# Half-array tiling of the attention score matmuls and probability transposes, with a reordered layer-0 memory attention

A Trainium2 kernel in Tile, reviewed for correctness before it was run.

## The reference

~~~python
import jax, jax.numpy as jnp
from jax import lax
import numpy as np
D_MODEL = 1024
BATCH = 1
SEQ = 512
DEPTH = 2
CHUNK = 64
N_A_LAYERS = DEPTH // 2
N_B_LAYERS = DEPTH - N_A_LAYERS
HEAD_DIM = 64
N_MIX_HEADS = (3 * D_MODEL // 4) // HEAD_DIM
D_MIX = N_MIX_HEADS * HEAD_DIM
N_MEM_HEADS = 4
D_MEMQ = D_MODEL - D_MIX
N_MEM = 256
LORA_W = 64
LORA_A = 64
LORA_V = 32
LORA_G = 128
LN_X_EPS = 64e-5
RMS_EPS = 1e-6
LEFT_CHUNKS = 8
BAND = (LEFT_CHUNKS + 1) * CHUNK
PAD_LEN = LEFT_CHUNKS * CHUNK
REL_CLIP = 256
REL_TABLE = CHUNK + REL_CLIP
D_FF = 256 * ((8 * D_MODEL // 3 + 255) // 256)
CONV_W = 3
kernel_name = 'hybrid_rwkv7_chunkattn_yoco_mem'
def rms_norm(x, g):
    xf = x.astype(jnp.float32)
    y = xf * lax.rsqrt(jnp.mean(xf * xf, axis=-1, keepdims=True) + RMS_EPS)
    return (y * g.astype(jnp.float32)).astype(x.dtype)
def token_shift(x):
    return jnp.pad(x[:, :-1], ((0, 0), (1, 0), (0, 0)))
def wkv7_scan(r, w, k, v, a, b):
    bsz, _, nh, hd = r.shape
    xs = tuple(jnp.swapaxes(t, 0, 1) for t in (r, w, k, v, a, b))
    def step(state, inp):
        r_t, w_t, k_t, v_t, a_t, b_t = inp
        sa = jnp.einsum('bhvk,bhk->bhv', state, a_t)
        state = (state * w_t[:, :, None, :] + sa[..., None] * b_t[:, :, None, :]
                 + v_t[..., None] * k_t[:, :, None, :])
        return state, jnp.einsum('bhvk,bhk->bhv', state, r_t)
    s0 = jnp.zeros((bsz, nh, hd, hd), jnp.float32)
    _, ys = lax.scan(step, s0, xs)
    return jnp.swapaxes(ys, 0, 1)
def rwkv7_time_mix(h, p_rkv, mu_rkv, mu_x, w0, w1, w2, a0, a1, a2, g1, g2,
                   k_k, k_a, r_k, lnx_w, lnx_b, v_first, v_res):
    bsz, seq, _ = h.shape
    f32 = jnp.float32
    dh = token_shift(h) - h
    xw = h + dh * mu_x[0]
    xa = h + dh * mu_x[1]
    xg = h + dh * mu_x[2]
    p_r, p_k, p_v = jnp.split(p_rkv, 3, axis=-1)
    r = p_r + (token_shift(p_r) - p_r) * mu_rkv[0]
    k = p_k + (token_shift(p_k) - p_k) * mu_rkv[1]
    v = p_v + (token_shift(p_v) - p_v) * mu_rkv[2]
    if v_res is None:
        v_first = v
    else:
        mu_v, v0, v1, v2 = v_res
        xv = h + dh * mu_v
        v = v + (v_first - v) * jax.nn.sigmoid(v0 + (xv @ v1) @ v2)
    w_log = (-jax.nn.softplus(-(w0 + jnp.tanh(xw @ w1) @ w2)) - 0.5).astype(f32)
    decay = jnp.exp(-jnp.exp(w_log))
    a = jax.nn.sigmoid(a0 + (xa @ a1) @ a2).astype(f32)
    g = jax.nn.sigmoid(xg @ g1) @ g2
    def heads(t):
        return t.astype(f32).reshape(bsz, seq, N_MIX_HEADS, HEAD_DIM)
    def per_head(p):
        return p.astype(f32).reshape(N_MIX_HEADS, HEAD_DIM)
    r_h, k_h, v_h, w_h, a_h = heads(r), heads(k), heads(v), heads(decay), heads(a)
    kk = k_h * per_head(k_k)
    kk = kk / jnp.maximum(jnp.sqrt(jnp.sum(kk * kk, axis=-1, keepdims=True)), 1e-12)
    k_h = k_h * (1.0 + (a_h - 1.0) * per_head(k_a))
    y = wkv7_scan(r_h, w_h, k_h, v_h, -kk, kk * a_h)
    mean = jnp.mean(y, axis=-1, keepdims=True)
    var = jnp.mean(jnp.square(y - mean), axis=-1, keepdims=True)
    y = (y - mean) * lax.rsqrt(var + LN_X_EPS) * per_head(lnx_w) + per_head(lnx_b)
    y = y + jnp.sum(r_h * k_h * r_k.astype(f32), axis=-1, keepdims=True) * v_h
    out = y.reshape(bsz, seq, D_MIX).astype(h.dtype) * g
    return out, v_first
def rel_bias_band(table):
    i = jnp.arange(CHUNK)[:, None]
    j = jnp.arange(BAND)[None, :]
    dist = i + PAD_LEN - j
    idx = jnp.clip(dist, -(CHUNK - 1), REL_CLIP) + (CHUNK - 1)
    return table[:, idx].astype(jnp.float32)
def chunk_attention(q, k_pad, v_pad, bias):
    bsz, nh, seq, hd = q.shape
    n_chunks = seq // CHUNK
    scale = HEAD_DIM ** -0.5
    neg = jnp.finfo(jnp.float32).min
    def one_chunk(c):
        start = c * CHUNK
        qc = lax.dynamic_slice_in_dim(q, start, CHUNK, axis=2)
        kc = lax.dynamic_slice_in_dim(k_pad, start, BAND, axis=2)
        vc = lax.dynamic_slice_in_dim(v_pad, start, BAND, axis=2)
        s = jnp.einsum('bhqd,bhkd->bhqk', qc, kc).astype(jnp.float32) * scale + bias
        kpos = start - PAD_LEN + jnp.arange(BAND)
        s = jnp.where(kpos >= 0, s, neg)
        p = jax.nn.softmax(s, axis=-1).astype(vc.dtype)
        return jnp.einsum('bhqk,bhkd->bhqd', p, vc)
    o = lax.map(one_chunk, jnp.arange(n_chunks))
    return o.transpose(1, 0, 3, 2, 4).reshape(bsz, seq, nh * hd)
def memory_attention(q_mem, mem_n, w_mem_kv):
    bsz, seq, _ = q_mem.shape
    k_m, v_m = jnp.split(mem_n @ w_mem_kv, 2, axis=-1)
    q = q_mem.reshape(bsz, seq, N_MEM_HEADS, HEAD_DIM)
    k = k_m.reshape(bsz, -1, N_MEM_HEADS, HEAD_DIM)
    v = v_m.reshape(bsz, -1, N_MEM_HEADS, HEAD_DIM)
    s = jnp.einsum('bshd,bmhd->bhsm', q, k).astype(jnp.float32) * HEAD_DIM ** -0.5
    p = jax.nn.softmax(s, axis=-1).astype(v.dtype)
    return jnp.einsum('bhsm,bmhd->bshd', p, v).reshape(bsz, seq, D_MEMQ)
def conv_glu(h, w_in, conv_w, conv_b, w_out):
    seq = h.shape[1]
    gate, val = jnp.split(h @ w_in, 2, axis=-1)
    gp = jnp.pad(gate, ((0, 0), (CONV_W - 1, 0), (0, 0)))
    conv = conv_b + sum(conv_w[j] * gp[:, j:j + seq] for j in range(CONV_W))
    return (jax.nn.gelu(conv, approximate=False) * val) @ w_out
def setup_inputs(seed: int = 0) -> dict:
    key = jax.random.key(seed)
    ks = iter(jax.random.split(key, 48))
    f32 = jnp.float32
    D = D_MODEL
    NA, NB = N_A_LAYERS, N_B_LAYERS
    NV = max(NA - 1, 0)
    def nrm(shape, scale):
        return jax.random.normal(next(ks), shape, f32) * scale
    def gain(shape):
        return 1.0 + nrm(shape, 0.02)
    def unif(shape):
        return jax.random.uniform(next(ks), shape, f32)
    n = jnp.arange(D_MIX, dtype=f32) / (D_MIX - 1)
    w0_base = -6.5 + 5.0 * n ** 0.85
    return {
        'x': nrm((BATCH, SEQ, D), 1.0),
        'mem': nrm((BATCH, N_MEM, D), 1.0),
        'mem_norm': gain((D,)),
        'ln1': gain((DEPTH, D)),
        'ln2': gain((DEPTH, D)),
        'w_out': nrm((DEPTH, D, D), D ** -0.5),
        'w_mem_kv': nrm((DEPTH, D, 2 * D_MEMQ), D ** -0.5),
        'ffn_in': nrm((DEPTH, D, 2 * D_FF), D ** -0.5),
        'ffn_conv': nrm((DEPTH, CONV_W, D_FF), CONV_W ** -0.5),
        'ffn_conv_b': nrm((DEPTH, D_FF), 0.02),
        'ffn_out': nrm((DEPTH, D_FF, D), D_FF ** -0.5),
        'a_w_in': nrm((NA, D, 3 * D_MIX + D_MEMQ), D ** -0.5),
        'a_mu_rkv': unif((NA, 3, D_MIX)),
        'a_mu_x': unif((NA, 3, D)),
        'a_w0': w0_base[None, :] + nrm((NA, D_MIX), 0.1),
        'a_w1': nrm((NA, D, LORA_W), D ** -0.5),
        'a_w2': nrm((NA, LORA_W, D_MIX), 0.1 * LORA_W ** -0.5),
        'a_a0': nrm((NA, D_MIX), 0.1),
        'a_a1': nrm((NA, D, LORA_A), D ** -0.5),
        'a_a2': nrm((NA, LORA_A, D_MIX), 0.1 * LORA_A ** -0.5),
        'a_g1': nrm((NA, D, LORA_G), D ** -0.5),
        'a_g2': nrm((NA, LORA_G, D_MIX), LORA_G ** -0.5),
        'a_k_k': 0.85 + nrm((NA, D_MIX), 0.02),
        'a_k_a': gain((NA, D_MIX)),
        'a_r_k': nrm((NA, N_MIX_HEADS, HEAD_DIM), 0.1),
        'a_lnx_w': gain((NA, D_MIX)),
        'a_lnx_b': nrm((NA, D_MIX), 0.02),
        'a_mu_v': unif((NV, D)),
        'a_v0': 1.0 + nrm((NV, D_MIX), 0.1),
        'a_v1': nrm((NV, D, LORA_V), D ** -0.5),
        'a_v2': nrm((NV, LORA_V, D_MIX), 0.1 * LORA_V ** -0.5),
        'ln_kv': gain((D,)),
        'w_kv': nrm((D, 2 * D_MIX), D ** -0.5),
        'b_w_in': nrm((NB, D, D_MIX + D_MEMQ), D ** -0.5),
        'b_rel': nrm((NB, N_MIX_HEADS, REL_TABLE), 0.2),
        'ln_f': gain((D,)),
    }
def reference(x, mem, mem_norm, ln1, ln2, w_out, w_mem_kv, ffn_in, ffn_conv, ffn_conv_b,
              ffn_out, a_w_in, a_mu_rkv, a_mu_x, a_w0, a_w1, a_w2, a_a0, a_a1, a_a2,
              a_g1, a_g2, a_k_k, a_k_a, a_r_k, a_lnx_w, a_lnx_b, a_mu_v, a_v0, a_v1, a_v2,
              ln_kv, w_kv, b_w_in, b_rel, ln_f):
    bsz, seq, _ = x.shape
    mem_n = rms_norm(mem, mem_norm)
    v_first = None
    k_pad = v_pad = None
    for layer in range(DEPTH):
        if layer < N_A_LAYERS:
            i = layer
            h = rms_norm(x, ln1[layer])
            p = h @ a_w_in[i]
            v_res = None if i == 0 else (a_mu_v[i - 1], a_v0[i - 1], a_v1[i - 1], a_v2[i - 1])
            mix, v_first = rwkv7_time_mix(
                h, p[..., :3 * D_MIX], a_mu_rkv[i], a_mu_x[i], a_w0[i], a_w1[i], a_w2[i],
                a_a0[i], a_a1[i], a_a2[i], a_g1[i], a_g2[i], a_k_k[i], a_k_a[i], a_r_k[i],
                a_lnx_w[i], a_lnx_b[i], v_first, v_res)
            q_mem = p[..., 3 * D_MIX:]
        else:
            j = layer - N_A_LAYERS
            if j == 0:
                k_s, v_s = jnp.split(rms_norm(x, ln_kv) @ w_kv, 2, axis=-1)
                def to_band(t):
                    t = t.reshape(bsz, seq, N_MIX_HEADS, HEAD_DIM).transpose(0, 2, 1, 3)
                    return jnp.pad(t, ((0, 0), (0, 0), (PAD_LEN, 0), (0, 0)))
                k_pad, v_pad = to_band(k_s), to_band(v_s)
            h = rms_norm(x, ln1[layer])
            p = h @ b_w_in[j]
            q = p[..., :D_MIX].reshape(bsz, seq, N_MIX_HEADS, HEAD_DIM).transpose(0, 2, 1, 3)
            mix = chunk_attention(q, k_pad, v_pad, rel_bias_band(b_rel[j]))
            q_mem = p[..., D_MIX:]
        mo = memory_attention(q_mem, mem_n, w_mem_kv[layer])
        x = x + jnp.concatenate([mix, mo], axis=-1) @ w_out[layer]
        x = x + conv_glu(rms_norm(x, ln2[layer]), ffn_in[layer], ffn_conv[layer],
                         ffn_conv_b[layer], ffn_out[layer])
    return rms_norm(x, ln_f)
_drawn_inputs = setup_inputs
def setup_inputs(seed=0):
    import zlib
    import numpy as np
    out = dict(_drawn_inputs(seed))
    spreads = {}
    factors = {'mem_norm': 8.0,
     'ln1': 3.005,
     'ln2': 2.725,
     'ffn_conv_b': 3.866,
     'a_w1': 8.0,
     'a_w2': 8.0,
     'a_k_k': 25.558,
     'a_k_a': 5.244,
     'a_lnx_w': 5.522,
     'a_lnx_b': 13.948,
     'ln_kv': 8.0,
     'b_rel': 3.491,
     'ln_f': 8.642}
    for name, (base, spread) in spreads.items():
        noise = np.random.default_rng([zlib.crc32(name.encode()), seed]).standard_normal(out[name].shape)
        drawn = base * np.exp(spread * noise) if base else spread * noise
        out[name] = __import__('jax').numpy.asarray(drawn.astype(out[name].dtype))
    for name, factor in factors.items():
        out[name] = (out[name] * factor).astype(out[name].dtype)
    return out
~~~

## The kernel before

This version passed the check below.

Parts that the change does not touch are left out, as marked.

~~~python
import math
from contextlib import ExitStack
import numpy as np
import concourse.bass as bass
import concourse.tile as tile
from concourse import mybir
from concourse._compat import with_exitstack
F32 = mybir.dt.float32
F32R = mybir.dt.float32r
AF = mybir.ActivationFunctionType
ALU = mybir.AluOpType
AX = mybir.AxisListType
I32 = mybir.dt.int32
PSUM = bass.MemoryType.PSUM
P = 128
S = 512
KD = 8
NPAIR = 6
NFF = 22
NMEM = 256
NCH = 8
RMS_EPS = 1e-6
LN_X_EPS = 64e-5
WIDE_K, WIDE_Y = (2, 3), (1, 2)
RS_K = 0.7232077432987396
RS_B, RS_C = -0.653698263378653, 0.8934251408618696
RS_D, RS_E = -3.069160394934084, 2.756275598910502
_VEC = [
# ... lines 29 to 37 left out
VOFF = {}
# ... lines 39 to 42 left out
NVEC = _o
_CST = [("ident", 128), ("ones_d", 2), ("blk1", 128), ("blkc", 128), ("hs1", 2), ("hsm", 2),
        ("m1", 128), ("i64", 64), ("x0", 128)]
COFF = {}
# ... lines 47 to 50 left out
NCST = _o
# ... lines 52 to 73 left out
def weave(gens, tc=None):
    live = [[g[0], float(g[1]), 0.0, 0.0, g[2] if len(g) > 2 else 0, None] for g in gens]
    now = 0.0
    while live:
# ... lines 78 to 90 left out
        if callable(y):
            e[5] = y
            continue
        cost, wait = y if isinstance(y, tuple) else (y, 0)
        now += cost
        e[2] += cost
        e[3] = now + wait
W_AT = {"whi": 0, "wlo": 32}
W_NARROW = 16
APART = range(2, 20, 2)
@with_exitstack
def trunk_kernel(ctx, tc, A, out):
    nc = tc.nc
    PE, V, SC, GP = nc.tensor, nc.vector, nc.scalar, nc.gpsimd
    cp = ctx.enter_context(tc.tile_pool(name="cp", bufs=1))
    wp = ctx.enter_context(tc.tile_pool(name="wp", bufs=3))
    dp = ctx.enter_context(tc.tile_pool(name="dp", bufs=1, space=bass.MemoryType.DRAM))
    turns, held = {"whi": 0, "wlo": 0}, set()
    def wtile(name, dt=F32R, tag=None, at=None, slot=None):
# ... lines 110 to 118 left out
        t = wp.tile([P, 1056], dt, name=name, tag=tag or name, bufs=1 if name in turns else 2)
        return t[:, at:at + 1024]
    banks = {}
    def open_banks(stack, **n):
        for k, b in n.items():
            banks[k] = stack.enter_context(tc.tile_pool(name="ps" + k, bufs=b, space=PSUM))
    open_banks(ctx, D=2)
    cst = cp.tile([P, NCST], F32, name="cst")
    vec = cp.tile([P, NVEC + 28], F32, name="vec")[:, :NVEC]
    r1h = cp.tile([P, KD, S], F32R, name="r1h", tag="r1h")
    r1l = cp.tile([P, KD, S], F32R, name="r1l", tag="r1l")
    acc = cp.tile([P, S], F32, name="acc")
    rho = cp.tile([P, S], F32, name="rho")
    rc = cp.tile([P, 12], F32, name="rc")[:, :4]
# ... lines 133 to 137 left out
    def ps_d(shape=(P, S)):
        return banks["D"].tile(list(shape), F32, name="psd", tag="psd")
    def ps_s(shape=(P, S)):
        return banks["S"].tile(list(shape), F32, name="pss", tag="pss")
    def ps_l(shape=(P, S)):
        return banks["L"].tile(list(shape), F32, name="psl", tag="psl")
    def ps_f():
        return banks["F"].tile([P, S], F32, name="psf", tag="psf")
    def ups():
        return ps_s((P, 8, 64))
    def open_tmp(stack, n):
        banks["tmp"] = stack.enter_context(tc.tile_pool(name="ep", bufs=n))
    def tmp(dt=F32, shape=(P, S)):
        return banks["tmp"].tile(list(shape), dt, name="tmp", tag="tmp")
    lo_on = [0]
    raw_at = [None]
    def split_w(raw, n, src=None, pin=lambda i: i, first=False, hold=False, at=None):
        hi = wtile("whi", at=at)
        lo = wtile("wlo", at=at)
# ... lines 157 to 169 left out
    def raw_w(src, n=1024):
        raw = wtile("wraw", F32)
        raw_at[0] = nc.sync.dma_start(raw[:, :n], src)
        return raw[:, :n]
    def load_w(src, n=1024, lo=None, at=None):
        return split_w(raw_w(src, n), n, src if (lo_on[0] if lo is None else lo) else None, at=at)
    def mm3(ps, wh, wl, ah, al, start, stop):
# ... lines 177 to 180 left out
    KO = [0, 2, 4, 6, 1, 3, 5, 7]
# ... lines 182 to 206 left out
    def rsqrt_small(pool, a, n, r=None):
        if r is None:
            r = pool.tile([P, 8], F32, name="rsq", tag="rsq")
        y, q, u = (pool.tile([P, 8], F32, name="rsq" + x, tag="rsq" + x) for x in "yqu")
# ... lines 211 to 219 left out
    def rsqrt_steps(pool, a, n):
        r = pool.tile([P, 8], F32, name="rsq", tag="rsq")
        q = pool.tile([P, 8], F32, name="rsq2", tag="rsq2")
# ... lines 223 to 241 left out
    na, nr = (cp.tile([P, 8], F32, name=n_) for n_ in ("na", "nr"))
    def norm_steps(acc_, rho_, n=4, rc_=None, tied=False, apart=False, into=(None, None), root=None):
        if tied:
            yield 0, 3000
        ps = ps_s()
        with behind_dense() if tied else ExitStack():
            for t in range(n):
                PE.matmul(ps[:, 2 * t:2 * t + 2], acc_[:, t * P:(t + 1) * P], C("ones_d"), start=True, stop=True)
        a = into[0] or cp.tile([P, 8], F32, name="rha", tag="rha")
        V.tensor_scalar(a[:, :n], ps[:, 0:2 * n:2], RMS_EPS, None, op0=ALU.add)
        r = root(cp, a[:, :n], n) if root else rsqrt_small(cp, a[:, :n], n, into[1])
        if rc_ is not None:
            V.tensor_copy(rc_[:, :n], r[:, :n])
# ... lines 255 to 257 left out
        if apart:
            yield 0
        pt = ps_s()
        for t in range(n):
            PE.transpose(pt[:, t * P:(t + 1) * P], bc[:, t * P:(t + 1) * P], C("ident"))
        SC.copy(rho_, pt[:, :n * P])
        yield n * 110
    def norm_rho(*args):
        run(norm_steps(*args))
    def mem_attention(l, score, cost, dst, pr_tile, pt_tile):
        prs, pts = {}, {}
        def rows(f, hh):
            st = cp.tile([P, 16], F32, name="mst", tag="mst", bufs=2)
            for q2 in range(2):
                pp_ = prs[f, hh, q2] = pr_tile(hh, q2)
                ps = ps_s()
                for qq in range(2):
                    score(ps[:, qq * 256:(qq + 1) * 256], f, hh, slice((q2 * 2 + qq) * P, (q2 * 2 + qq + 1) * P))
                yield cost
                V.tensor_reduce(st[:, q2 * 2:q2 * 2 + 2], ps[:].rearrange("p (a b) -> p a b", a=2),
                                axis=AX.X, op=ALU.max, negate=True)
                for qq in range(2):
                    qt = q2 * 2 + qq
                    SC.activation(pp_[:, qq * 256:(qq + 1) * 256], ps[:, qq * 256:(qq + 1) * 256], AF.Exp,
                          bias=st[:, qt:qt + 1], accum_out=st[:, 4 + qt:5 + qt])
                V.reciprocal(st[:, 8 + q2 * 2:10 + q2 * 2], st[:, 4 + q2 * 2:6 + q2 * 2])
                for qq in range(2):
                    qt = q2 * 2 + qq
                    V.tensor_scalar(pp_[:, qq * 256:(qq + 1) * 256], pp_[:, qq * 256:(qq + 1) * 256],
                                    st[:, 8 + qt:9 + qt], None, op0=ALU.mult)
        def turn(f, hh):
            for kt in range(2):
                ps = ps_s()
                for qt in range(4):
                    o = (qt % 2) * 256 + kt * P
                    PE.transpose(ps[:, qt * P:(qt + 1) * P], prs[f, hh, qt // 2][:, o:o + P], C("ident"))
                yield 430
                t_ = pts[f, hh, kt] = pt_tile(f, hh, kt)
                SC.copy(t_, ps[:])
        def values(f):
            pso = ps_s()
            for kt in range(2):
                for hh in range(2):
                    hs = slice(hh * 64, hh * 64 + 64)
                    PE.matmul(pso[hs, :], vm[l][:, kt, (f * 2 + hh) * 64:(f * 2 + hh + 1) * 64], pts[f, hh, kt],
                              start=kt == 0, stop=kt == 1)
            yield 1720
            dst(f, pso)
        for f in range(2):
            for hh in range(2):
                yield from rows(f, hh)
                n = f * 2 + hh
                if n > 0:
                    yield from turn((n - 1) // 2, (n - 1) % 2)
                if n == 2:
                    yield from values(0)
        yield from turn(1, 1)
        yield from values(1)
    def mem_cost(score):
        return 2 * (2 * (2 * score + 2 * 430) + 1720)
    def out_ahead(l, act, order, n, pre):
        for m in range(n):
            w = load_w(A["w_out"][l, m])
            ps = ps_d()
            pre.append((w, ps))
            yield from dense(ps[:], [(w, K8)], act, order=order, stop=False)
    def out_proj(l, act, taken, xT, order, pre=(), done=()):
        for m in range(KD):
            if m < len(pre):
                w, ps = pre[m]
                run(dense(ps[:], [(w, K8)], act, order=[k for k in order if k not in done], start=False))
# ... lines 329 to 335 left out
    def ffn(l, hp, U, T, new_x, xT, after=None, tokens=None):
        (Uh, Ul), (Th, Tl) = U, T
        gain = f"ln2_{l}"
        sp = hp.tile([P, 7, S], F32, name="sp", tag="sp")
        hid32 = {j: sp[:, j] for j in range(7)}
        XU = lambda o, h: [tuple(t[:, 2 * k + o, h * 256:h * 256 + 256] for t in (Uh, Ul)) for k in range(4)]
        XT = lambda i: [tuple(t[:, 2 * k + i // 2, i % 2 * 256:i % 2 * 256 + 256] for t in (Th, Tl)) for k in range(4)]
        def prod(ps, w, x, late=False):
            (wh, wl), o, *ol = w
            ol = ol[0] if ol else o
            for ks in ((0, 1, 2), (3,)) if late else (range(4),):
                for k in ks:
                    for n in range(2):
                        PE.matmul(ps, wh[:, o + k * P:o + k * P + P], x[k][n], start=k == n == 0, stop=False)
                for k in ks:
                    PE.matmul(ps, wl[:, ol + k * P:ol + k * P + P], x[k][0], start=False, stop=k == 3)
        pinned = [True]
        def keep(ins):
            return tc.keep_in_program_order(ins) if pinned[0] else ins
        h1, h2 = slice(0, 256), slice(256, 512)
        G1, S2, G2, V2, S3, S1, V1 = range(7)
        S4 = V1
        class Seven:
            def __init__(self, j):
                self.j, self.slot, self.apart = j, 1 + j % 2, j in APART
            def load(self):
                self.raw = hp.tile([P, 7, S], F32, name="raw", tag="raw", bufs=2)
# ... lines 363 to 368 left out
            def rest_apart(self):
                self.lows = [tmp(F32R) for _ in range(2)]
                for n, low in enumerate(self.lows):
                    SC.activation(low[:], self.raw[:, G2 + n], AF.Copy, scale=-1.0)
                    GP.dma_start(low[:], self.second[:, n], accum_op=ALU.add)
            def rest(self):
                self.low = wtile("wlv", tag="wraw", at=W_NARROW)
                keep(SC.activation(self.low[:], self.pair(G2), AF.Copy, scale=-1.0))
                GP.dma_start(self.low[:].rearrange("p (a s) -> p a s", a=2), self.second, accum_op=ALU.add)
            def rest1(self):
                self.slot = 1 + self.j % 2
                self.low1 = wtile("wlo", at=W_NARROW, slot=self.slot)
                keep(SC.activation(self.low1[:, :S], self.raw[:, G1], AF.Copy, scale=-1.0))
                GP.dma_start(self.low1[:, :S], A["ffn_in"][l, self.j, 0][:, 0:S], accum_op=ALU.add)
# ... lines 383 to 544 left out
        BLOCK = {"g1": 0, "v1": 1, "g2": 2, "v2": 3}
# ... lines 546 to 562 left out
        def chunk(raw, c, spare=False):
# ... lines 564 to 572 left out
            return hi, lo, n
        def rows(pss, act, k0, ch, first, last):
            hi, lo, n = ch
            for t, ps in pss:
# ... lines 577 to 581 left out
            for t, ps in pss:
                ts = slice(t * P, t * P + P)
                for i in range(n):
                    PE.matmul(ps[:], act[0][:, k0 + i, ts], lo[:, i * S:i * S + S], start=False, stop=bool(last) and t in last and i == n - 1)
        def seventh(pss, raw, act, first=True, last=True, read=None, side=()):
            pss, side = list(enumerate(pss)), iter(side)
            if read is None:
# ... lines 589 to 593 left out
            for p in pss:
# ... lines 595 to 597 left out
                read(p[0])
        def plain(pss, half, cs, new, ends=(), order=(0, 1, 2, 3), side=(), at=None):
            side = iter(side)
            for c in cs:
# ... lines 602 to 607 left out
        def out_by_seven():
            raw, rs = (hp.tile([P, 7, S], F32, name="raw", tag="raw", bufs=2) for _ in range(2))
# ... lines 610 to 678 left out
            sl = hp.tile([P, 7, S], F32R, name="sl", tag="raw", bufs=2)
# ... lines 680 to 759 left out
    HS = (top, bot)
# ... lines 761 to 763 left out
    lp = actx.enter_context(tc.tile_pool(name="lp", bufs=1))
    kmT0 = lp.tile([P, 2, NMEM], F32, name="kmT0")
    vm0 = lp.tile([P, 2, 256], F32, name="vm0")
    vm = {0: vm0}
    kv1 = dp.tile([2, P, 2, 256], F32, name="kv1", tag="kv1")
    gsh = lp.tile([P, S], F32R, name="gsh")
    gsl = lp.tile([P, S], F32R, name="gsl")
    zw = lp.tile([P, S], F32R, name="zw")
    E = lp.tile([P, NCH, 65], F32, name="E")
    Tt3 = lp.tile([P, 3, NCH, 64], F32, name="Tt3")
    Tts = [Tt3[:, n_] for n_ in range(3)]
    om = lp.tile([P, 18], F32, name="om")
    blk1 = lp.tile([P, P], F32R, name="blk1")
    zs = lp.tile([P, S], F32R, name="zs")
    kneg = lp.tile([P, 6], F32, name="kneg")
    oka, kah = (lp.tile([P, 6], F32, name=n_) for n_ in ("oka", "kah"))
    aw0h = lp.tile([P, 12], F32, name="aw0h")
    Xs = [lp.tile([P, 8, 16], F32, name="Xs" + "ab"[n_]) for n_ in range(2)]
    kp = actx.enter_context(tc.tile_pool(name="kp", bufs=1))
    def kt_(name, shape=(P, S), bufs=None, dt=F32):
        if bufs is None:
            return kp.tile(list(shape), dt, name=name, tag=name)
        return kp.tile(list(shape), dt, name=name, tag=name, bufs=bufs)
# ... lines 787 to 819 left out
    mrc = lp.tile([P, 4], F32, name="mrc")
# ... lines 821 to 846 left out
    with tc.issue_after(last_x[0].ins), tc.issue_after(last_x[1].ins):
# ... lines 848 to 864 left out
        for X in Xs:
            V.tensor_copy(X[:, :, 0], C("x0").rearrange("p (m i) -> p m i", i=16)[:, :, 0])
    for t_ in Tts:
        for h in range(2):
            GP.memset(t_[h * 64 + 32:h * 64 + 64, :, 0:32], 0.0)
    def lora_pair(idx, w, wm):
        pa, pb = ps_l(), ps_l()
# ... lines 872 to 890 left out
    def mem_kv():
        norm = norm_steps(macc[:, :NMEM], macc[:, NMEM:], 2, mrc, True, False, (None, None), rsqrt_steps)
        yield next(norm)
        yield next(norm)[0]
        for l in range(2):
            km, vm_ = (kmT0, vm0) if l == 0 else (tmp(F32, (P, 2, 256)) for _ in range(2))
            for f in range(2):
                w = load_w(A["w_memk"][l, f])
                ps = ps_l()
                yield from dense(ps[:, :NMEM], [(w, K8)], pair_of(mh, ml))
                yield from norm
                V.tensor_tensor(km[:, f], ps[:, :NMEM], macc[:, NMEM:], op=ALU.mult)
            ps = [ps_l(), ps_l()]
            for u in range(2):
                wh, wl = load_w(A["w_memv"][l, u])
                for j in range(4):
                    k = u * 4 + j
                    for t in range(2):
                        ws = slice(j * 256, (j + 1) * 256)
                        ts = slice(t * P, (t + 1) * P)
                        pt = ps[t][:, :256]
                        PE.matmul(pt, mh[:, k, ts], wh[:, ws], start=k == 0, stop=False)
                        PE.matmul(pt, ml[:, k, ts], wh[:, ws], start=False, stop=False)
                        PE.matmul(pt, mh[:, k, ts], wl[:, ws], start=False, stop=k == 7)
                    yield 650
            for t in range(2):
                SC.activation(vm_[:, t], ps[t][:, :256], AF.Copy, scale=mrc[:, t:t + 1])
            if l:
                nc.sync.dma_start(kv1[0], km)
                nc.sync.dma_start(kv1[1], vm_)
    MEMKV_COST = 2 * (16 * 648 + 8 * 650) + 600
    def c3(ap):
        return ap.rearrange("p (c t) -> p c t", c=NCH)
    I64 = COFF["i64"][0]
    def head_rsqrt(sq, sel, fix, bank, tied=False):
        ps = bank()
        with behind_dense() if tied else ExitStack():
            for t in range(4):
                PE.matmul(ps[:, 2 * t:2 * t + 2], sq[:, t * P:(t + 1) * P], C(sel), start=True, stop=True)
        a = kt_("hra", (P, 8), bufs=2)
        fix(a[:], ps[:, 0:8])
# ... lines 932 to 936 left out
        for t in range(4):
            PE.transpose(pt[:, t * P:(t + 1) * P], bc[:, t * P:(t + 1) * P], C("ident"))
        yield pt
    rsc = lp.tile([P, 3], F32, name="rsc")
    for n_, v_ in enumerate((RS_B / 2, RS_D / 2, LN_X_EPS)):
        GP.memset(rsc[:, n_:n_ + 1], v_)
    def head_wide(src, fix, bank, tied=False):
# ... lines 944 to 961 left out
    U = [(c, h, HS[h], HS[1 - h]) for c in range(NCH) for h in range(2)]
    MC = 16 * 80
    d2s = [dp.tile([2, 8, 2, 4, NCH, 32], F32, name="d2" + "ab"[n_], tag="d2" + "ab"[n_]) for n_ in range(2)]
    def prepare(i, T):
# ... lines 966 to 969 left out
        for h in range(2):
            nc.sync.dma_start(wa[HS[h]], A["wa2"][i].rearrange("p (a f) -> p a f", a=2))
        wah = kt_("wah", (P, 2, P), dt=F32R)
        wal = kt_("wal", (P, 2, P), dt=F32R)
        split_to(wah[:], wal[:], wa[:])
        pz = ps_s()
        pa = ps_s()
        PE.matmul(pz[:], wah[:, 0], zw[:], start=True, stop=False)
        PE.matmul(pa[:], wah[:, 1], zs[:], start=True, stop=False)
# ... lines 979 to 1000 left out
        KB = kt_("KB", (P, NCH, 3, 64), bufs=2)
        AR = kt_("AR", (P, NCH, 2, 64), bufs=2)
# ... lines 1003 to 1013 left out
        def keys():
# ... lines 1015 to 1038 left out
            d1 = dp.tile([2, 4, NCH, 16, 16], F32, name="d1", tag="d1", bufs=2)
# ... lines 1040 to 1109 left out
    PREP_COST = 24 * 648 + 860 + 700 + 430 + MC + 430
    def front(i, T, nxt=None):
        v, KB, AR, Tt, Lc, Tc = c3(T["v"][:]), T["KB"], T["AR"], T["Tt"], T["Lc"], T["Tc"]
        ML = kt_("ML", (P, 2, NCH, 192), bufs=2)
# ... lines 1114 to 1126 left out
        VT = kt_("VT", (P, 3, NCH, 64), bufs=2)
# ... lines 1128 to 1172 left out
        Y = kt_("Y", (P, NCH, 16))
# ... lines 1174 to 1193 left out
    FRONT_COST = 2 * 1000 + 1000 + 3 * 800
# ... lines 1195 to 1197 left out
    def other_tiles():
# ... lines 1199 to 1203 left out
        return part(0, 64), mq, part(512, 32), part(768, 32), g[:, 0], g[:, 1], ps_d
    def back(i, T, dst, tiles=own_tiles, go=None):
        Rq, dE, bon, ML, VT, Tt = (T[n] for n in ("Rq", "dE", "bon", "ML", "VT", "Tt"))
        W, MQ, X5, Tl, g2h, g2l, bank = tiles()
# ... lines 1208 to 1299 left out
    BACK_COST = 2 * 650 + 2 * MC + 4 * 1100 + 1700 + 6 * 150 + 7 * 150 + 700 + 1080
    mixd = dp.tile([4, P, S], F32, name="mixd", tag="mixd")
# ... lines 1302 to 1307 left out
    def q_mem(src, act, qm):
        for f in range(2):
            w = load_w(src(f))
            ps = ps_d()
            yield from dense(ps[:], [(w, K8)], act)
            V.scalar_tensor_tensor(qm[f], ps[:], 0.125, rho[:], op0=ALU.mult, op1=ALU.mult)
    def dst_mem(f, pso):
        SC.copy(r1h[:, 6 + f], pso[:])
        V.tensor_tensor(r1l[:, 6 + f], pso[:], r1h[:, 6 + f], op=ALU.subtract)
    def flush_mix():
        for m in range(4):
            t_ = tmp()
            with tc.issue_after(Ts[NPAIR - 1]["sent"].ins):
                nc.sync.dma_start(t_[:], mixd[m])
            split_to(r1h[:, m], r1l[:, m], t_[:])
            yield 1
    def chain(*gs_):
        for g in gs_:
            yield from g
    def lora_one():
        with tc.issue_after(norm_at[0].ins):
            *_, lw_ = lora_split(1, lora_load(1))
        yield from lora_pair(1, *lw_)
        held.clear()
    lora0 = lora_pair(0, *lw)
# ... lines 1333 to 1347 left out
    with tc.issue_after(norm_at[0].ins):
        for m in range(KD):
            sq = macc[:, :NMEM] if m == 0 else tmp()[:, :NMEM]
            SC.activation(sq, memT[m // 4][:, m % 4], AF.Square)
            if m:
                V.tensor_tensor(macc[:, :NMEM], macc[:, :NMEM], sq, op=ALU.add)
        for m in range(KD):
            src = memT[m // 4][:, m % 4]
# ... lines 1356 to 1365 left out
    for st_ in range(NPAIR - 1):
        gens = [(front(st_, Ts[st_], Ts[st_ + 1]), 1.069 * FRONT_COST), (prepare(st_ + 1, Ts[st_ + 1]), .971 * PREP_COST)]
        if st_ > 0:
            gens.insert(0, (back(st_ - 1, Ts[st_ - 1], dst_mix), 1.003 * BACK_COST))
        weave(gens, tc)
    qmA = [kt_("kn")[:], kt_("kh")[:]]
    spare = flat(kt_("KB", (P, NCH, 3, 64), bufs=2), 3)
    ptA = [spare[:, 0], spare[:, 1], spare[:, 2], E[:].rearrange("p c t -> p (c t)")[:, :S]]
    prA = [kt_("a"), kt_("Ei")]
    def score_a(ps, f, hh, qc):
        PE.matmul(ps, qmA[f][HS[hh], qc], kmT0[HS[hh], f], start=True, stop=True)
    mA = mem_attention(0, score_a, 860, dst_mem, lambda hh, q2: prA[q2] if hh else kt_("krv", bufs=2),
                       lambda f, hh, kt: ptA[hh * 2 + kt])
    over = set()
    def later(ns):
        yield 0, ns
    def told(g, n):
        yield from g
        over.add(n)
    def ahead():
        yield lambda: "mem" in over and "state" in Ts[NPAIR - 1]
        yield from out_ahead(0, act1, AHEAD, 2, pre)
    AHEAD = [0, 1, 2, 3, 4, 6, 7]
    a_, b_ = NPAIR - 2, NPAIR - 1
    weave([(told(back(a_, Ts[a_], dst_mix), "back"), 1.5 * BACK_COST),
           (chain(front(b_, Ts[b_]), later(6000), back(b_, Ts[b_], dst_mix, other_tiles, lambda: "back" in over)),
            1.5 * (FRONT_COST + BACK_COST)),
           (told(chain(q_mem(lambda f: A["wA"][18 + f], hact, qmA), flush_mix(), mA), "mem"),
            16 * 648 + mem_cost(860)),
           (ahead(), 14 * 648)], tc)
    lo_on[0] = 0
    actx.close()
    mid = ctx.enter_context(tc.tile_pool(name="mid", bufs=1))
    xT = mid.tile([P, KD, S], F32, name="xT")
    def new_r(i, r, dt):
        return (cp, mid)[r - 1].tile([P, KD, S], dt, name=f"r{r}" + "hl"[i], tag=f"r{r}" + "hl"[i])
# ... lines 1402 to 1408 left out
    hp = fctx.enter_context(tc.tile_pool(name="hpA", bufs=1))
    def new_t():
        return [hp.tile([P, KD, S], F32R, name="t" + u, tag="t" + u) for u in "hl"]
    class Back:
        def __init__(self):
            self.open = {}
        def turn(self, th, mh, blk, ts=(0, 1)):
            if 0 in ts:
                self.open[th, mh] = [ps_s((P, 2, 2, P)) for _ in range(2)]
            pss = self.open[th, mh]
            for t in ts:
                for i in range(4):
                    PE.transpose(pss[i // 2][:, i % 2, t], blk(th, t, mh)[:, i * P:i * P + P], C("ident"))
            if 1 in ts:
                for n in range(2):
                    x_ = xT[:, mh * 4 + n * 2:mh * 4 + n * 2 + 2, th * 256:th * 256 + 256]
                    V.tensor_tensor(x_, x_, pss[n][:].rearrange("p m t c -> p m (t c)"), op=ALU.add)
        def load(self, _):
            self.first = [load_w(A["wB"][i]) for i in range(2)]
# ... lines 1428 to 1430 left out
        def begin(self):
            self.kv = [new_r(i, 1, F32R) for i in range(2)]
        def post(self, ms, ts):
            for gain, (h_, l_) in (("ln1_1", (r2h, r2l)), (None, (None, None)), ("ln_kv", self.kv)):
                for m in ms:
                    x_ = xT[:, m, ts]
                    if gain:
                        SC.activation(h_[:, m, ts], x_, AF.Copy, scale=Vc(gain, m))
                        V.scalar_tensor_tensor(l_[:, m, ts], x_, Vc(gain, m), h_[:, m, ts], op0=ALU.mult, op1=ALU.subtract)
                        continue
                    sq = acc if m == 0 else tmp()
                    SC.activation(sq[:, ts], x_, AF.Square)
                    if m:
                        V.tensor_tensor(acc[:, ts], acc[:, ts], sq[:, ts], op=ALU.add)
    back_ = Back()
    mixer = ffn(0, hp, (r2h, r2l), new_t(), lambda i, dt: new_r(i, 1, dt), xT, back_)
# ... lines 1447 to 1452 left out
    with ExitStack() as bctx:
        open_banks(bctx, S=6)
        open_tmp(bctx, 4)
        bp = bctx.enter_context(tc.tile_pool(name="bp", bufs=1))
        ap_ = bctx.enter_context(tc.tile_pool(name="ap", bufs=2))
        mixb = dp.tile([KD, P, S], F32, name="mixb", tag="mixb")
        kmT1, vm1 = (bp.tile([P, 2, 256], F32, name=n_) for n_ in ("kmT1", "vm1"))
# ... lines 1460 to 1474 left out
        LAG = 3
        UNITS = [0, 1, "m0", "m1", 2, 3, 4, 5]
# ... lines 1477 to 1485 left out
        def q_split(ps, T):
            q = tmp()
            V.scalar_tensor_tensor(q[:], ps[:], 0.125, rho[:], op0=ALU.mult, op1=ALU.mult)
            qs = ap_.tile([P, 2, S], F32R, name="qs", tag="qs", bufs=3)
            for h in range(2):
                SC.copy(qs[HS[h], h], q[HS[h]])
                V.tensor_tensor(qs[HS[1 - h], h], q[HS[h]], qs[HS[h], h], op=ALU.subtract)
            T["q"] = qs
        def k_proj(i, T, ps=None):
            yield after_unit(i, 2)
            if ps is None:
                w = load_w(A["w_kvk"][i])
                ps = ps_d()
                yield from dense(ps[:], [(w, K8)], act1)
            k_ = tmp()
            V.tensor_tensor(k_[:], ps[:], rho[:], op=ALU.mult)
            ks = ap_.tile([P, 2, S], F32R, name="ks", tag="ks")
            kl = ap_.tile([P, 2, S], F32R, name="kl", tag="kl")
            for h in range(2):
                SC.copy(ks[HS[h], h], k_[HS[h]])
                SC.copy(ks[HS[1 - h], h], k_[HS[h]])
                for rows_ in HS:
                    V.tensor_tensor(kl[rows_, h], k_[HS[h]], ks[HS[h], h], op=ALU.subtract)
            T["k"] = ks, kl
        vS = {}
        def v_proj(g, wv=None):
            yield lambda: g < 2 or 2 * g - 3 in done
            vS[g] = ap_.tile([P, 4, 256], F32, name="vS", tag="vS")
            wv = wv or [load_w(A["w_kvv"][g, u], at=W_NARROW) for u in range(2)]
            for t2 in range(2):
                pp_ = ps_d() if g else ps_s()
                for t in (2 * t2, 2 * t2 + 1):
                    pt = pp_[:, (t % 2) * 256:(t % 2) * 256 + 256]
                    ts = slice(t * P, (t + 1) * P)
                    for k in range(8):
                        wh, wl = wv[k // 4]
                        ws = slice((k % 4) * 256, (k % 4 + 1) * 256)
                        PE.matmul(pt, r1h[:, k, ts], wh[:, ws], start=k == 0, stop=False)
                        PE.matmul(pt, r1l[:, k, ts], wh[:, ws], start=False, stop=False)
                        PE.matmul(pt, r1h[:, k, ts], wl[:, ws], start=False, stop=k == 7)
                        yield 324
                    SC.activation(vS[g][:, t], pt, AF.Copy, scale=rc[:, t:t + 1])
        def attention(i, T):
            yield lambda: "k" in T and i // 2 in vS
            qs, (ks, kl) = T["q"], T["k"]
            big = [ap_.tile([P, S], F32, name="big", tag="big", bufs=3) for hh in range(2)]
            for hh in range(2):
                nc.sync.dma_start(big[hh], A["rel"][i][:, hh])
                GP.memset(big[hh][0:64, 448:512], -1e30)
            pts = [ap_.tile([P, 4, S], F32, name="ptT", tag="ptT", bufs=3) for hh in range(2)]
            sbs = {}
            def rows(hh, qt):
                n = (qt + 1) * P
                st = ap_.tile([P, 4], F32, name="st", tag="st", bufs=6)
                ps = ps_s()
                qc = slice(qt * P, (qt + 1) * P)
                PE.matmul(ps[:, :n], qs[:, hh, qc], ks[:, hh, :n], start=True, stop=False)
                PE.matmul(ps[:, :n], qs[:, hh, qc], kl[:, hh, :n], start=False, stop=True)
                yield n * 0.94
                sb = sbs[hh, qt] = ap_.tile([P, S], F32, name="sb", tag="sb", bufs=4)
                V.tensor_tensor_reduce(sb[:, :n], ps[:, :n], big[hh][:, S - n:S], -1.0, 3e38,
                                       op0=ALU.add, op1=ALU.min, accum_out=st[:, 0:1])
                SC.activation(sb[:, :n], sb[:, :n], AF.Exp, scale=-1.0, bias=st[:, 0:1], accum_out=st[:, 1:2])
                V.reciprocal(st[:, 2:3], st[:, 1:2])
                V.tensor_scalar(sb[:, :n], sb[:, :n], st[:, 2:3], None, op0=ALU.mult)
            def turn(hh, qt):
                n = (qt + 1) * P
                pst_ = ps_s()
                for kt in range(qt + 1):
                    PE.transpose(pst_[:, kt * P:(kt + 1) * P], sbs[hh, qt][:, kt * P:(kt + 1) * P], C("ident"))
                yield n * 0.85
                SC.copy(pts[hh][:, 0:qt + 1, qt * P:(qt + 1) * P], pst_[:, :n].rearrange("p (a b) -> p a b", b=P))
            us = [(hh, qt) for qt in range(4) for hh in range(2)]
            for n, u in enumerate(us):
                yield from rows(*u)
                if n >= LAG:
                    yield from turn(*us[n - LAG])
            for u in us[-LAG:]:
                yield from turn(*u)
            pso = ps_s()
            for kt in range(4):
                for hh in range(2):
                    PE.matmul(pso[HS[hh], kt * P:], vS[i // 2][:, kt, (i % 2 * 2 + hh) * 64:(i % 2 * 2 + hh + 1) * 64],
                              pts[hh][:, kt, kt * P:], start=kt == 0, stop=kt == 3)
            yield 2300
            done.add(i)
# ... lines 1572 to 1576 left out
        ATT_COST = 2 * 1280 * 1.7 + 2300
# ... lines 1578 to 1581 left out
        run(dense(pq[1][:], [(first[1], K8)], act2, order=K8[0:4], stop=False))
        wk, pk = load_w(A["w_kvk"][0]), ps_s()
        run(dense(pk[:], [(wk, K8)], act1, order=K8[0:4], stop=False))
        run(dense(pq[0][:], [(first[0], K8)], act2, order=K8[4:8], start=False))
# ... lines 1586 to 1588 left out
        run(dense(pk[:], [(wk, K8)], act1, order=K8[4:8], start=False))
        wv = [load_w(A["w_kvv"][0, u], at=W_NARROW) for u in range(2)]
        run(norm)
        for i in range(2):
            q_split(pq[i], Tb[i])
        run(chain(k_proj(0, Tb[0], pk), v_proj(0, wv)))
        ptB = {}
        def pt_tile(f, hh, kt):
            if f not in ptB:
                ptB[f] = ap_.tile([P, 4, S], F32, name="ptT", tag="ptT", bufs=3)
            return ptB[f][:, hh * 2 + kt]
        Tm = [{}, {}]
        def mem_qk(f):
            yield from q_proj(6 + f, Tm[f], f"m{f}")
            yield after_unit(f"m{f}", 2)
            ks = ap_.tile([P, 2, S], F32R, name="ks", tag="ks")
            kl = ap_.tile([P, 2, S], F32R, name="kl", tag="kl")
            for h in range(2):
                SC.copy(ks[HS[h], h, :NMEM], kmT1[HS[h], f])
                SC.copy(ks[HS[1 - h], h, :NMEM], kmT1[HS[h], f])
                for rows_ in HS:
                    V.tensor_tensor(kl[rows_, h, :NMEM], kmT1[HS[h], f], ks[HS[h], h, :NMEM], op=ALU.subtract)
            Tm[f]["k"] = ks, kl
        def score_b(ps, f, hh, qc):
            ks, kl = Tm[f]["k"]
            PE.matmul(ps, Tm[f]["q"][:, hh, qc], ks[:, hh, :NMEM], start=True, stop=False)
            PE.matmul(ps, Tm[f]["q"][:, hh, qc], kl[:, hh, :NMEM], start=False, stop=True)
        def dst_memb(f, pso):
            put_aside(6 + f, pso[:])
            done.add(f"m{f}")
        def wait_for(c):
            yield c
        memB = mem_attention(1, score_b, 430, dst_memb,
                             lambda hh, q2: ap_.tile([P, S], F32, name="sb", tag="sb", bufs=4), pt_tile)
        pre = []
        att = [attention(i, Tb[i]) for i in range(NPAIR)]
        weave([(chain(*att[:2], wait_for(lambda: "k" in Tm[1]), memB, *att[2:]), NPAIR * ATT_COST + mem_cost(430)),
               (chain(k_proj(1, Tb[1]), mem_qk(0), mem_qk(1), v_proj(1), *qk(2), *qk(3), v_proj(2), q_proj(4, Tb[4]),
                      q_proj(5, Tb[5]), take_back(0, 1), k_proj(4, Tb[4]), take_back(2, 6, 7), k_proj(5, Tb[5]),
                      take_back(3),
# ... lines 1629 to 1631 left out
    with ExitStack() as fctx:
        open_banks(fctx, S=2, F=4)
        open_tmp(fctx, 6)
        hp = fctx.enter_context(tc.tile_pool(name="hpB", bufs=1))
        class Tokens:
            def __init__(self):
                self.ss = cp.tile([P, 8], F32, name="ss")
# ... lines 1639 to 1641 left out
            def rest(self, t, mh, o, op):
                ps = ps_s()
                for i in range(4):
                    PE.transpose(ps[:, i * P:i * P + P], xT[:, mh * 4 + i, t * P:t * P + P], C("ident"))
                if op is None:
                    SC.copy(o, ps[:])
# ... lines 1648 to 1656 left out
            def out(self, th, ts, blk):
                ss, n = self.ss, len(ts)
                for t in ts:
                    self.square(th, t, 1, blk)
                o_ = 2 * th + ts[0]
                a = cp.tile([P, 8], F32, name="fa", tag="fa")
                V.scalar_tensor_tensor(a[:, :n], ss[:, o_:o_ + n], RMS_EPS, ss[:, 4 + o_:4 + o_ + n], op0=ALU.add, op1=ALU.add)
                r_ = rsqrt_small(cp, a[:, :n], n)
                for t in ts:
                    rt, o, o2 = r_[:, t - ts[0]:t - ts[0] + 1], blk(th, t, 0), blk(th, t, 1)
                    SC.activation(o, o, AF.Copy, scale=rt)
                    nc.sync.dma_start(outs[2 * th + t, :, 0:S], o)
# ... lines 1669 to 1683 left out
def layout(i):
    g = {k: np.asarray(v) for k, v in i.items()}
    A = {}
    A["xT"] = np.ascontiguousarray(g["x"][0].T.reshape(KD, P, S).transpose(1, 0, 2))
    A["memT"] = np.ascontiguousarray(g["mem"][0].T.reshape(KD, P, NMEM).transpose(1, 0, 2))
    v = {"mem_norm": g["mem_norm"], "ln_kv": g["ln_kv"], "ln_f": g["ln_f"],
         "mu_r": g["a_mu_rkv"][0, 0], "mu_k": g["a_mu_rkv"][0, 1], "mu_v": g["a_mu_rkv"][0, 2],
# ... lines 1691 to 1733 left out
def kernel(**inputs):
# ... lines 1735 to 1738 left out
    A = layout(inputs)
    nc = _bacc.Bacc("TRN2", target_bir_lowering=False, num_devices=1)
    arrays, aps = {}, {}
    for name, a in A.items():
        arrays[f"in_{name}_dram"] = a
        aps[name] = nc.dram_tensor(f"in_{name}_dram", a.shape, _mybir.dt.from_np(a.dtype), kind="ExternalInput").ap()
    out = nc.dram_tensor("out_0_dram", (S * KD * P,), F32, kind="ExternalOutput").ap()
# ... lines 1746 to 1751 left out
~~~

## The change

The change packs small PE work into halves of the array. Probability transposes are split into two 64-row transposes that go to two PSUM banks through a shared helper `turned`, and layer-0 memory scores become four 64x64-tile matmuls per query block (`QUADS`) covering both heads at once. Layer-0 memory attention therefore computes the score rows of both heads together, then turns both, then multiplies by the values. The weave costs drop to match the shorter PE time.

~~~diff
--- before.py
+++ after.py
@@ -263,18 +263,28 @@
         SC.copy(rho_, pt[:, :n * P])
         yield n * 110
     def norm_rho(*args):
         run(norm_steps(*args))
-    def mem_attention(l, score, cost, dst, pr_tile, pt_tile):
+    def turned(ps, at, src, of):
+        for i in range(2):
+            PE.transpose(ps[i][:, at:at + 64], src[i * 64:i * 64 + 64, of:of + P], C("i64")[i * 64:i * 64 + 64])
+    def mem_attention(l, score, cost, dst, pr_tile, pt_tile, pt_copy):
         prs, pts = {}, {}
-        def rows(f, hh):
-            st = cp.tile([P, 16], F32, name="mst", tag="mst", bufs=2)
-            for q2 in range(2):
+        def scores(f, hhs, q2):
+            ps = {hh: ps_s() for hh in hhs}
+            for qq in range(2):
+                score({hh: ps[hh][:, qq * 256:(qq + 1) * 256] for hh in hhs}, f,
+                      slice((q2 * 2 + qq) * P, (q2 * 2 + qq + 1) * P))
+            return ps
+        def rows(f, hhs):
+            sts = {hh: cp.tile([P, 16], F32, name="mst", tag="mst", bufs=2) for hh in hhs}
+            for q2, hh in [(q2, hh) for q2 in range(2) for hh in hhs]:
                 pp_ = prs[f, hh, q2] = pr_tile(hh, q2)
-                ps = ps_s()
-                for qq in range(2):
-                    score(ps[:, qq * 256:(qq + 1) * 256], f, hh, slice((q2 * 2 + qq) * P, (q2 * 2 + qq + 1) * P))
-                yield cost
+                st = sts[hh]
+                if hh == hhs[0]:
+                    pss = scores(f, hhs, q2)
+                    yield cost * len(hhs)
+                ps = pss[hh]
                 V.tensor_reduce(st[:, q2 * 2:q2 * 2 + 2], ps[:].rearrange("p (a b) -> p a b", a=2),
                                 axis=AX.X, op=ALU.max, negate=True)
                 for qq in range(2):
                     qt = q2 * 2 + qq
@@ -285,16 +295,18 @@
                     qt = q2 * 2 + qq
                     V.tensor_scalar(pp_[:, qq * 256:(qq + 1) * 256], pp_[:, qq * 256:(qq + 1) * 256],
                                     st[:, 8 + qt:9 + qt], None, op0=ALU.mult)
         def turn(f, hh):
+            ps = [ps_s() for _ in range(2)]
             for kt in range(2):
-                ps = ps_s()
                 for qt in range(4):
-                    o = (qt % 2) * 256 + kt * P
-                    PE.transpose(ps[:, qt * P:(qt + 1) * P], prs[f, hh, qt // 2][:, o:o + P], C("ident"))
-                yield 430
-                t_ = pts[f, hh, kt] = pt_tile(f, hh, kt)
-                SC.copy(t_, ps[:])
+                    turned(ps, (kt * 4 + qt) * 64, prs[f, hh, qt // 2], (qt % 2) * 256 + kt * P)
+                yield 270
+            ts = [pt_tile(f, hh, kt) for kt in range(2)]
+            for kt in range(2):
+                pts[f, hh, kt] = ts[kt]
+            for i in range(2):
+                pt_copy(f, hh, i, ps[i][:].rearrange("p (k q c) -> p k q c", k=2, c=64))
         def values(f):
             pso = ps_s()
             for kt in range(2):
                 for hh in range(2):
@@ -302,20 +314,28 @@
                     PE.matmul(pso[hs, :], vm[l][:, kt, (f * 2 + hh) * 64:(f * 2 + hh + 1) * 64], pts[f, hh, kt],
                               start=kt == 0, stop=kt == 1)
             yield 1720
             dst(f, pso)
-        for f in range(2):
-            for hh in range(2):
-                yield from rows(f, hh)
-                n = f * 2 + hh
-                if n > 0:
-                    yield from turn((n - 1) // 2, (n - 1) % 2)
-                if n == 2:
+        if l == 0:
+            for f in range(2):
+                yield from rows(f, (0, 1))
+                yield from turn(f, 0)
+                yield from turn(f, 1)
+                if f:
                     yield from values(0)
-        yield from turn(1, 1)
+        else:
+            for f in range(2):
+                for hh in range(2):
+                    yield from rows(f, (hh,))
+                    n = f * 2 + hh
+                    if n > 0:
+                        yield from turn((n - 1) // 2, (n - 1) % 2)
+                    if n == 2:
+                        yield from values(0)
+            yield from turn(1, 1)
         yield from values(1)
     def mem_cost(score):
-        return 2 * (2 * (2 * score + 2 * 430) + 1720)
+        return 2 * (2 * (2 * score + 2 * 270) + 1720)
     def out_ahead(l, act, order, n, pre):
         for m in range(n):
             w = load_w(A["w_out"][l, m])
             ps = ps_d()
@@ -921,8 +941,9 @@
     MEMKV_COST = 2 * (16 * 648 + 8 * 650) + 600
     def c3(ap):
         return ap.rearrange("p (c t) -> p c t", c=NCH)
     I64 = COFF["i64"][0]
+    QUADS = ((0, 0), (1, 1), (0, 1), (1, 0))
     def head_rsqrt(sq, sel, fix, bank, tied=False):
         ps = bank()
         with behind_dense() if tied else ExitStack():
             for t in range(4):
@@ -1371,12 +1392,16 @@
     qmA = [kt_("kn")[:], kt_("kh")[:]]
     spare = flat(kt_("KB", (P, NCH, 3, 64), bufs=2), 3)
     ptA = [spare[:, 0], spare[:, 1], spare[:, 2], E[:].rearrange("p c t -> p (c t)")[:, :S]]
     prA = [kt_("a"), kt_("Ei")]
-    def score_a(ps, f, hh, qc):
-        PE.matmul(ps, qmA[f][HS[hh], qc], kmT0[HS[hh], f], start=True, stop=True)
-    mA = mem_attention(0, score_a, 860, dst_mem, lambda hh, q2: prA[q2] if hh else kt_("krv", bufs=2),
-                       lambda f, hh, kt: ptA[hh * 2 + kt])
+    def score_a(ps, f, qc):
+        for hh, n in QUADS:
+            PE.matmul(ps[hh][HS[n]], qmA[f][HS[hh], qc.start + n * 64:qc.start + n * 64 + 64], kmT0[HS[hh], f], start=True, stop=True)
+    def pt_copy_a(f, hh, i, half):
+        for kt in range(2):
+            SC.copy(ptA[hh * 2 + kt].rearrange("p (q c) -> p q c", c=P)[:, :, i * 64:i * 64 + 64], half[:, kt])
+    mA = mem_attention(0, score_a, 450, dst_mem, lambda hh, q2: prA[q2] if hh else kt_("krv", bufs=2),
+                       lambda f, hh, kt: ptA[hh * 2 + kt], pt_copy_a)
     over = set()
     def later(ns):
         yield 0, ns
     def told(g, n):
@@ -1390,9 +1415,9 @@
     weave([(told(back(a_, Ts[a_], dst_mix), "back"), 1.5 * BACK_COST),
            (chain(front(b_, Ts[b_]), later(6000), back(b_, Ts[b_], dst_mix, other_tiles, lambda: "back" in over)),
             1.5 * (FRONT_COST + BACK_COST)),
            (told(chain(q_mem(lambda f: A["wA"][18 + f], hact, qmA), flush_mix(), mA), "mem"),
-            16 * 648 + mem_cost(860)),
+            16 * 648 + mem_cost(450)),
            (ahead(), 14 * 648)], tc)
     lo_on[0] = 0
     actx.close()
     mid = ctx.enter_context(tc.tile_pool(name="mid", bufs=1))
@@ -1547,22 +1572,25 @@
                                        op0=ALU.add, op1=ALU.min, accum_out=st[:, 0:1])
                 SC.activation(sb[:, :n], sb[:, :n], AF.Exp, scale=-1.0, bias=st[:, 0:1], accum_out=st[:, 1:2])
                 V.reciprocal(st[:, 2:3], st[:, 1:2])
                 V.tensor_scalar(sb[:, :n], sb[:, :n], st[:, 2:3], None, op0=ALU.mult)
-            def turn(hh, qt):
-                n = (qt + 1) * P
-                pst_ = ps_s()
-                for kt in range(qt + 1):
-                    PE.transpose(pst_[:, kt * P:(kt + 1) * P], sbs[hh, qt][:, kt * P:(kt + 1) * P], C("ident"))
-                yield n * 0.85
-                SC.copy(pts[hh][:, 0:qt + 1, qt * P:(qt + 1) * P], pst_[:, :n].rearrange("p (a b) -> p a b", b=P))
-            us = [(hh, qt) for qt in range(4) for hh in range(2)]
-            for n, u in enumerate(us):
-                yield from rows(*u)
-                if n >= LAG:
-                    yield from turn(*us[n - LAG])
-            for u in us[-LAG:]:
-                yield from turn(*u)
+            def turn(qt):
+                n = qt + 1
+                ps = [ps_s() for _ in range(2)]
+                for hh in range(2):
+                    for kt in range(n):
+                        turned(ps, (hh * n + kt) * 64, sbs[hh, qt], kt * P)
+                    yield n * 68
+                for hh in range(2):
+                    for i in range(2):
+                        SC.copy(pts[hh][:, 0:n, qt * P + i * 64:qt * P + i * 64 + 64],
+                                ps[i][:, hh * n * 64:(hh + 1) * n * 64].rearrange("p (k c) -> p k c", c=64))
+            for qt in range(4):
+                yield from rows(0, qt)
+                yield from rows(1, qt)
+                if qt:
+                    yield from turn(qt - 1)
+            yield from turn(3)
             pso = ps_s()
             for kt in range(4):
                 for hh in range(2):
                     PE.matmul(pso[HS[hh], kt * P:], vS[i // 2][:, kt, (i % 2 * 2 + hh) * 64:(i % 2 * 2 + hh + 1) * 64],
@@ -1596,8 +1624,11 @@
         def pt_tile(f, hh, kt):
             if f not in ptB:
                 ptB[f] = ap_.tile([P, 4, S], F32, name="ptT", tag="ptT", bufs=3)
             return ptB[f][:, hh * 2 + kt]
+        def pt_copy(f, hh, i, half):
+            to = ptB[f][:, hh * 2:hh * 2 + 2].rearrange("p k (q c) -> p k q c", c=P)
+            SC.copy(to[:, :, :, i * 64:i * 64 + 64], half)
         Tm = [{}, {}]
         def mem_qk(f):
             yield from q_proj(6 + f, Tm[f], f"m{f}")
             yield after_unit(f"m{f}", 2)
@@ -1608,19 +1639,20 @@
                 SC.copy(ks[HS[1 - h], h, :NMEM], kmT1[HS[h], f])
                 for rows_ in HS:
                     V.tensor_tensor(kl[rows_, h, :NMEM], kmT1[HS[h], f], ks[HS[h], h, :NMEM], op=ALU.subtract)
             Tm[f]["k"] = ks, kl
-        def score_b(ps, f, hh, qc):
+        def score_b(pss, f, qc):
             ks, kl = Tm[f]["k"]
-            PE.matmul(ps, Tm[f]["q"][:, hh, qc], ks[:, hh, :NMEM], start=True, stop=False)
-            PE.matmul(ps, Tm[f]["q"][:, hh, qc], kl[:, hh, :NMEM], start=False, stop=True)
+            for hh, ps in pss.items():
+                PE.matmul(ps, Tm[f]["q"][:, hh, qc], ks[:, hh, :NMEM], start=True, stop=False)
+                PE.matmul(ps, Tm[f]["q"][:, hh, qc], kl[:, hh, :NMEM], start=False, stop=True)
         def dst_memb(f, pso):
             put_aside(6 + f, pso[:])
             done.add(f"m{f}")
         def wait_for(c):
             yield c
         memB = mem_attention(1, score_b, 430, dst_memb,
-                             lambda hh, q2: ap_.tile([P, S], F32, name="sb", tag="sb", bufs=4), pt_tile)
+                             lambda hh, q2: ap_.tile([P, S], F32, name="sb", tag="sb", bufs=4), pt_tile, pt_copy)
         pre = []
         att = [attention(i, Tb[i]) for i in range(NPAIR)]
         weave([(chain(*att[:2], wait_for(lambda: "k" in Tm[1]), memB, *att[2:]), NPAIR * ATT_COST + mem_cost(430)),
                (chain(k_proj(1, Tb[1]), mem_qk(0), mem_qk(1), v_proj(1), *qk(2), *qk(3), v_proj(2), q_proj(4, Tb[4]),
~~~

## The check

The check is the build for the chip, then a run in the instruction-level simulator with its race detector on. The run must end, and the outputs must be finite and agree with the reference within bounds. The ways it can end:

A. it passes
B. a data race: two accesses to the same memory (SBUF, PSUM or DRAM) that nothing orders, a PSUM bank conflict among them
C. a semaphore race: a wait that different increments can meet, or an increment or clear that is not ordered with a wait and can change what the wait sees
D. deadlock or hang: instructions wait on each other for ever, whether the build finds the cycle, the simulator stops, or the run times out
E. NaN or inf turns up in an output or on the way
F. wrong values: finite, but they differ from the reference by more than the check allows
G. a read of memory that was never written or still holds another tile's data, or an access out of bounds
H. the build refuses the kernel: no space, an operand or instruction that the hardware rules do not allow, or a check of the builder such as low-precision accumulation
I. the chip stops the program with an error

## The review, before the run

**Layer-0 probability buffers, the least trusted place.** `turn(f, hh)` writes the transposed probabilities and `values(f)` reads them through `pts[f, hh, kt]`. For layer 0 the storage comes from `lambda f, hh, kt: ptA[hh * 2 + kt]`. `ptA` has four entries and `f` does not enter the index, so both values of `f` share the same bytes.

The old trip order was rows(0,0); rows(0,1), turn(0,0); rows(1,0), turn(0,1), values(0); rows(1,1), turn(1,0); turn(1,1); values(1). There `values(0)` read all four entries before `turn(1,0)` overwrote any.

The new `l == 0` loop gives:
- f=0: rows, turn(0,0), turn(0,1). All four `ptA` entries hold heads 0 and 1.
- f=1: rows, turn(1,0), turn(1,1), and only then `if f: yield from values(0)`. All four entries now hold heads 2 and 3.
- values(1) follows.

`values(0)` therefore multiplies the probabilities of heads 2 and 3 by `vm[0][:, kt, 0:64]` and `[64:128]`, the values of heads 0 and 1. The dictionary keys differ, but the views behind them are the same.

Nothing reports this. The copies in `pt_copy_a` precede the matmuls in program order, so the read is ordered after the newer write. The bytes are initialised and belong to the same tiles. The result is finite and wrong.

Size of the error: `mem_norm` is scaled by 8 and `ln1` by 3. Scores have a spread of about 3·8·8/8 = 24, so the softmax is close to one-hot and another head's probabilities pick other memory rows. The values have a spread near 8. 128 wrong columns through `w_out` (1/32) shift x by about 8·√2·√128/32 ≈ 4 per element. No plausible bound hides that.

**Score quadrants.** `ps[hh][HS[n]]` gets `qmA[f][HS[hh], qc.start + n*64 ...]` against `kmT0[HS[hh], f]`: K=64, M=64, N=256. Each (hh, n) is covered once. The two row tiles write different banks, so the collision that the Trainium skill's PSUM page gives for different row tiles in one bank and quadrant does not arise between them. Each matmul is its own start/stop group, so the clearing of accumulate bits does no harm. Safe.

**`turned`.** Input [64,128] and a 64x64 identity give [128,64], with the row halves in `ps[0]` and `ps[1]`. This needs `C("i64")` to hold an identity in each partition half. Its definition is hidden, but 64 columns on 128 partitions and the per-head use fit.

**Layouts.** Offset `(kt*4+qt)*64` fills 512 columns and matches `"p (k q c)"` with k=2, c=64. The destination column `qt*128 + i*64 + c` is right for both `pt_copy_a` and `pt_copy`. In attention, `(hh*n+kt)*64` peaks at 512 columns for qt=3, and the copies cover `pts[hh][:, 0:n, qt*P...]`, all that the value matmul reads. Safe.

**SBUF slots.** `sb` has 4 slots. At `rows(1, qt)` the live tiles are two from qt-1 and two from qt, so four. Layer-1 memory attention also peaks at four. `mst` has 2 slots and layer 0 holds two. `krv` has 2 slots, and both are read by `turn(f,0)` before f=1 writes again. `ptT` in layer 1 is keyed by `f` through `ptB[f]`, and `values(0)` still precedes `turn(1,0)` there.

**PSUM slots.** In layer 1 one chain uses S at a time, holding two of 6. In layer 0 memory attention now holds two S tiles over a yield instead of one, beside `front` and `back`, whose bodies and S count are hidden. This leaves some risk of a slot deadlock at build.

**Engine ordering.** Semaphores are generated; the change adds no manual ones. Copies read a bank only after its transposes. No race seen.

Chances: A 4%, B 1%, C 0.5%, D 5%, E 0.5%, F 86%, G 1%, H 1.5%, I 0.5%.
Forecast: F.

## The result

The version gave wrong values.

~~~text
output 0 (1, 512, 1024): relative error 7.076e-01 (under 2e-2 is asked for); farthest at (0, 262, 144): 21.749250411987305 for -14.368440628051758
~~~

## The repair

A later version passed the same check. Against the failing version:

~~~diff
--- before.py
+++ after.py
@@ -312,22 +312,22 @@
                 for hh in range(2):
                     hs = slice(hh * 64, hh * 64 + 64)
                     PE.matmul(pso[hs, :], vm[l][:, kt, (f * 2 + hh) * 64:(f * 2 + hh + 1) * 64], pts[f, hh, kt],
                               start=kt == 0, stop=kt == 1)
             yield 1720
             dst(f, pso)
         if l == 0:
             for f in range(2):
                 yield from rows(f, (0, 1))
+                if f:
+                    yield from values(0)
                 yield from turn(f, 0)
                 yield from turn(f, 1)
-                if f:
-                    yield from values(0)
         else:
             for f in range(2):
                 for hh in range(2):
                     yield from rows(f, (hh,))
                     n = f * 2 + hh
                     if n > 0:
                         yield from turn((n - 1) // 2, (n - 1) % 2)
                     if n == 2:
                         yield from values(0)
~~~

## Why

**The fault.** In layer 0 the transposed probabilities of both values of `f` live in the same four places. The tile function is `lambda f, hh, kt: ptA[hh * 2 + kt]`, and `f` is not in the index. `pts[0, hh, kt]` and `pts[1, hh, kt]` are different dictionary keys for one set of bytes. Each matmul of `values(0)` must therefore be issued before the copies of `turn(1, 0)` or `turn(1, 1)` that overwrite what it reads.

The version before kept to that. Its order around the boundary was rows(1,0), turn(0,1), values(0), rows(1,1), turn(1,0).

The changed loop does not:

- f=0: `rows(0, (0, 1))`, `turn(0, 0)`, `turn(0, 1)`. `ptA[0]` to `ptA[3]` hold heads 0 and 1.
- f=1: `rows(1, (0, 1))`, `turn(1, 0)`, `turn(1, 1)`. `pt_copy_a` overwrites all four with heads 2 and 3.
- Then `if f: yield from values(0)`, and after the loop `values(1)`.

`values(0)` multiplies the probabilities of head 2 by the values of head 0, `vm[0][:, kt, 0:64]`, and those of head 3 by the values of head 1, `vm[0][:, kt, 64:128]`. `dst_mem(0, pso)` stores the product in `r1h[:, 6]` and `r1l[:, 6]`. That is 128 columns of the concatenated mix, wrong for all 512 tokens. `values(1)` reads the right bytes.

**Why only the comparison sees it.** Every access is ordered. Dependencies follow the order in which the code issues the instructions, so the matmuls of `values(0)` wait for the newer copies and read them whole. The bytes are initialised and belong to live tiles, so no race, stale-tile read or NaN arises. What is left is a finite wrong product. It passes through `w_out`, the layer-0 feed-forward network and all of layer 1, and comes out as the relative error of 7.076e-01 against the 2e-2 asked for.

**The repair.** It moves the two lines `if f:` / `yield from values(0)` from after `turn(f, 1)` to just after `rows(f, (0, 1))`, and changes nothing else. The order becomes rows(0), turn(0,0), turn(0,1), rows(1), values(0), turn(1,0), turn(1,1), values(1). `rows(1, ...)` writes score banks in PSUM, the `mst` statistics and the untransposed probabilities in `prA` and `krv`, and does not touch `ptA`. The copies of `turn(1, 0)` are now issued after the matmuls that read heads 0 and 1, so they must wait for them. This is a cure, because the values read are the right ones. Indexing `ptA` by `f` would also remove the sharing but would need four more places of the same size (not run).

The quadrant scores in `score_a`, the helper `turned`, the layouts of `pt_copy_a` and `pt_copy`, the attention's new `turn(qt)` and the costs all stay as they were in the version that passes. None of them is needed to explain the failure.

**Not settled.** No intermediate tensor was printed. The farthest element, (0, 262, 144), comes after a second layer and the last norm and cannot be traced to a head. The message alone would not single out this fault. The two-line repair that passes does.

## On a chip

A chip would give the same kind of wrong result: the overwrite and the later read are ordered by the generated semaphores, which keep to the issue order, so `values(0)` would read the probabilities of heads 2 and 3 there too, and nothing in this fault would raise an error. This rests on the code; no chip run is shown.

## The review in hindsight

The review named the cause and chose the right letter. The deciding step was to ask whether `f` enters the storage index, "`ptA` has four entries and `f` does not enter the index", and then to write both trip orders out side by side. It also said why nothing but the comparison would object: the read is ordered after the newer write, and the bytes are initialised and belong to the same tiles.

Its estimate of about 4 per element of x is plausible arithmetic from the input factors, but no run measured it.

There is one small gap. The slot check covers `krv` but not `prA`, which is also shared by both values of `f`. It is safe, since `turn(0, 1)` reads it before `rows(1, (0, 1))` writes it again, and that should have had its line. The doubt left open about layer-0 PSUM slots was fair with `front` and `back` hidden; the passing version, with the same slot use per step, answers it.

## What to carry to other kernels

When a loop over generators or stages is reordered, list each buffer whose index leaves out one of the loop variables, and check that the last reader of one trip is still issued before the first writer of the next. Distinct dictionary keys do not mean distinct memory, so follow each key to the tile or view behind it. Automatic semaphores keep to the order in which the code issues, so a reader of one live tile that is issued too late gets the newer data with no race and no uninitialised read; here only the comparison with the reference showed it.
